# A change to a kernel

A Trainium2 kernel in raw Bass. Each change is traced through the code before it is run; then its result is given, and at the end why.

## The inputs

From the reference program:

~~~python
D_MODEL = 1024
BATCH = 1
SEQ = 256
DEPTH = 4
N_MIXERS = 3
BLOCK = 128
N_BUCKETS = 32
MAX_DISTANCE = 128
N_BIAS_CH = 16
DA_HEADS = 8
DA_QK_DIM = 64
DA_V_DIM = 2 * DA_QK_DIM
SB_HEADS = 16
SB_DIM = D_MODEL // SB_HEADS
SW_Q_HEADS = 16
SW_KV_HEADS = 4
SW_DIM = 64
SW_WINDOW = 128
D_FF = 2752
CONV_W = 3
EPS = 1e-6
NEG = -1e30
N_A = (DEPTH + 2) // 3
N_B = (DEPTH + 1) // 3
N_C = DEPTH // 3
DEPTH_2 = 1
PLE_DIM = 256
D_POOL = 512
POOL_WINDOWS = (2, 4, 8, 16)
N_POOL_GROUPS = len(POOL_WINDOWS)
POOL_GROUP = D_POOL // N_POOL_GROUPS
D_ATTN = D_MODEL - D_POOL
N_HEADS = 8
HEAD_DIM = D_ATTN // N_HEADS
MOBA_BLOCK = 256
MOBA_TOPK = 3
Q_CHUNK = 32
NUM_BUCKETS = 32
D_FF_2 = 2816
CONV_WIDTH = 3
D_IN = D_POOL + 3 * D_ATTN
_drawn_inputs = setup_inputs
def setup_inputs(seed=0):
    out = dict(first_inputs(seed))
    for name, value in second_inputs(seed + 1).items():
        if name != "x":
            out[name + "_2"] = value
    return out
def setup_inputs(seed=0):
    import zlib
    import numpy as np
    out = dict(_drawn_inputs(seed))
    spreads = {}
    factors = {'sw_sinks': 4.085, 'conv_b_2': 5.066}
    for name, (base, spread) in spreads.items():
        noise = np.random.default_rng([zlib.crc32(name.encode()), seed]).standard_normal(out[name].shape)
        drawn = base * np.exp(spread * noise) if base else spread * noise
        out[name] = __import__('jax').numpy.asarray(drawn.astype(out[name].dtype))
    for name, factor in factors.items():
        out[name] = (out[name] * factor).astype(out[name].dtype)
    return out
~~~

## The kernel

This version passes the check below. Parts that the changes do not touch are left out, as marked.

~~~python
from contextlib import ExitStack
import numpy as np
import concourse.bass as bass
import concourse.mybir as mybir
from concourse.alu_op_type import AluOpType as ALU
F32 = mybir.dt.float32
F32R = mybir.dt.float32r
ACT = mybir.ActivationFunctionType
P = 128
S = 256
QB = 128
D = 1024
DT = D // P
FT = 22
RING = 3
# ... lines 16 to 18 left out
CAUSAL = QB + S
# ... lines 20 to 29 left out
STAGES = []
# ... lines 31 to 46 left out
FIRST_WEIGHTS = {}
# ... lines 48 to 60 left out
def build(nc, xT, w_std, params, consts, lam, onehot, tables, pT, out):
    ctx = ExitStack()
    with ctx:
# ... lines 64 to 72 left out
        h_lo = sb("h_lo", [P, DT, S], F32R)
# ... lines 74 to 85 left out
        rstd = sb("rstd", [P, S])
# ... lines 87 to 91 left out
        u_sb = sb("u_sb", [P, 4, S])
# ... lines 93 to 96 left out
        banks = [ctx.enter_context(nc.psum_tensor(f"bank{b}", [P, 2 * S], F32)) for b in range(8)]
        pj = banks[0:3]
        val_bank = banks[3:6]
# ... lines 100 to 106 left out
        used = sem("used")
# ... lines 108 to 133 left out
        first_scaled = sem("first_scaled")
        hf_done = sem("hf_done")
        h_hi_done = sem("h_hi_done")
        h_lo_even = sem("h_lo_even")
        h_lo_odd = sem("h_lo_odd")
# ... lines 139 to 184 left out
        def param(name, k=0, width=1):
            at = PARAM[name] + k
            return par[:, bass.ds(at, width)] if not isinstance(at, int) else par[:, at:at + width]
        def gain_of(app, k):
            if app == 8:
                return both_gains[:, k:k + 1]
# ... lines 191 to 198 stand in the diff
            if app > 8:
                return int(k not in (1, 3, 5))
            return int(app == 0 or k >= 6 or (app % 2 and k % 2))
        def raw_lo_count(app, k):
            e = raw_engine(app, k)
            return sum(raw_engine(a, t) == e for a in range(app + 1) for t in range(DT if a < app else k + 1))
        first_chunk = [c0 for kind, c0, _ in STAGES if kind in ("da", "sb", "sw", "mix", "up")]
# ... lines 206 to 208 left out
        def slot_of(c0, k):
            return (c0 + k) % RING
# ... lines 211 to 214 left out
        def ahead_up(j):
            return min(AHEAD, RING + j // 3)
        def ahead_first(layer, k):
            return min(AHEAD, RING + k // 3) if layer == 0 else AHEAD
# ... lines 219 to 222 left out
        for name, singles in ([("x", False)]
                              + [(f"{k}{l}", k == "down") for l in range(4) for k in ("wo", "down")]
# ... lines 225 to 235 left out
        def vec_copy(t):
            pair = (tmp[0:16, 0:2, :], tmp[0:16, 2:4, :], vtok[0:16, :, :])[t]
            return pair.rearrange("p a b -> p (a b)")[:, 0:NVEC]
# ... lines 239 to 261 left out
        def _(act):
            split = [1]
            def split_to(c):
                for n in range(split[0], min(c + 1, CHUNKS)):
                    if n >= SLOTS:
                        act.wait_ge(used, WEIGHTS[n - SLOTS] + 1)
# ... lines 268 to 272 left out
            def squares(name, j, source=None):
# ... lines 274 to 277 left out
                if source is None:
                    source = x[:, a:b, :].rearrange("p a b -> p (a b)")
                if name == "down3":
                    act.activation(sq[:, n, S:2 * S], source, ACT.Square, scale=root_gain[:, a:a + 1])
                act.activation(sq[:, n, to:end], source, ACT.Square).then_inc(sq_ready, 1)
# ... lines 283 to 287 left out
            def rms(norm):
                act.wait_ge(stat_done, norm + 1)
                chain(act.activation(rstd[:, :], ov[:, 0:S], ACT.Ln, bias=odd[:, 7:8], scale=1.0 / D))
                act.activation(rstd[:, :], rstd[:, :], ACT.Exp, scale=-0.5).then_inc(rstd_done, 1)
            def both_rms(norm):
                act.wait_ge(stat_done, norm + 1)
                chain(act.activation(rstd[:, :], ov[:, S:2 * S], ACT.Ln, bias=odd[:, 6:7], scale=1.0 / D))
                act.activation(rstd[:, :], rstd[:, :], ACT.Exp, scale=-0.5).then_inc(rstd_done, 1)
                chain(act.activation(tmp[:, 0, :], ov[:, 0:S], ACT.Ln, bias=odd[:, 7:8], scale=1.0 / D))
                act.activation(tmp[:, 0, :], tmp[:, 0, :], ACT.Exp, scale=-0.5).then_inc(final_rstd, 1)
            def split_h(app):
                for k in range(DT):
                    act.wait_ge(hf_done, app * DT + k + 1)
# ... lines 301 to 307 stand in the diff
            def load_tables(functions):
                act.add_instruction(mybir.InstLoadActFuncSet(name=nc.get_next_instruction_name(),
                                                             act_func_set_id=functions))
            def exps(s_half, slot, sink):
                act.wait_ge(nmax_ready, s_half + 1)
                if sink:
                    act.wait_ge(sink_shift, sink)
                    act.activation(small[:, slot, 4, :], small[:, slot, 4, :], ACT.Exp)
                for m in range(2):
                    for qb, (a, b) in enumerate(((0, QB), (QB, CAUSAL))):
                        n = 2 * m + qb
                        last = act.activation(prob[:, slot, m, a:b], prob[:, slot, m, a:b], ACT.Exp,
                                              bias=small[:, slot, 1, n:n + 1],
                                              accum_out=small[:, slot, 2, n:n + 1])
                last.then_inc(exp_done, 1)
            def copy_probT(s_half, slot, maps):
                act.wait_ge(trans_done, s_half + 1)
                for m in range(maps):
                    last = act.copy(probT[:, slot, m, :], tp[m][:, 0:CAUSAL])
                last.then_inc(probT_done, 1)
# ... lines 328 to 330 left out
            def head_squares(half, d_half, slot):
                act.wait_ge(pv_done, half + 1)
                act.copy(u_sb[:, slot, :], ov[:, 0:S]).then_inc(head_out, 1)
                act.wait_ge(head_out, d_half + 1)
                act.activation(u_sb[:, 2 + slot, :], u_sb[:, slot, :], ACT.Square).then_inc(head_sq, 1)
            def head_rms(d_half, slot):
                act.wait_ge(head_stat, d_half + 1)
                act.activation(u_sb[:, 2 + slot, :], tp[1][:, 0:S], ACT.Ln, bias=odd[:, 7:8],
                               scale=1.0 / P).then_inc(head_rstd, 1)
                act.wait_ge(head_rstd, d_half * 2 + 1)
                act.activation(u_sb[:, 2 + slot, :], u_sb[:, 2 + slot, :], ACT.Exp, scale=-0.5)\
                   .then_inc(head_rstd, 1)
            def head_high(d_half, slot, tile):
                act.wait_ge(head_norm, d_half + 1)
                act.copy(act_hi[:, tile, :], u_sb[:, slot, :]).then_inc(mix_hi, 1)
            def evac_qk(c, slot, to):
                act.wait_ge(used, c + 1)
                act.mul(proj[:, 2 * to, :], pj[slot][:, 0:S], 0.125)
                act.copy(proj[:, 2 * to + 1, :], pj[slot][:, S:2 * S]).then_inc(bank_free, 1)
            def evac_v(c, slot, half):
                act.wait_ge(used, c + 1)
                if half is not None:
                    act.wait_ge(pv_done, half + 1)
                act.copy(vtok[:, :, :], pj[slot][:, :].rearrange("p (b f) -> p b f", b=2)).then_inc(bank_free, 1)
# ... lines 355 to 385 left out
            prev = "x"
            for kind, c0, n in STAGES:
                if kind in ("da", "sb", "sw", "mix"):
# ... lines 389 to 400 left out
                    if kind == "mix":
                        for k in range(2):
                            if k:
                                act.wait_ge(bank_free, RING + c0 + 1)
                                act.wait_ge(used, c0 + k + 1)
                                act.copy(u_sb[:, 2 * k:2 * k + 2, :].rearrange("p a b -> p (a b)"),
                                         pj[slot_of(c0, k)][:, :]).then_inc(bank_free, 1)
# ... lines 408 to 410 left out
                    if kind in ("da", "mix"):
# ... lines 412 to 414 left out
                        def group(i, more):
# ... lines 416 to 422 left out
                            if not more and not da:
                                act.wait_ge(used, at + 1)
                                for g in range(4):
                                    bank = pj[slot_of(g0, g // 2 * 2)]
# ... lines 427 to 454 left out
                        else:
                            act.wait_ge(bank_free, RING + g0 + 1)
# ... lines 457 to 471 left out
                    elif kind == "sb":
# ... lines 473 to 485 left out
                        def a_exps(b, slot):
                            act.wait_ge(cum_done, b + slot + 1)
                            bank = (sc, tp)[slot]
# ... lines 489 to 511 left out
                        act.wait_ge(bank_free, RING + g0 + 1)
# ... lines 513 to 521 left out
                    else:
                        def evac_q(c, pair):
                            act.wait_ge(used, c + 1)
                            act.mul(proj[:, 2 * pair:2 * pair + 2, :].rearrange("p a b -> p (a b)"),
                                    pj[c % RING][:, :], 0.125).then_inc(bank_free, 1)
                        act.wait_ge(bank_free, RING + c0 + 1)
                        ahead(c0)
                        act.wait_ge(used, c0 + 2)
# ... lines 530 to 549 left out
                elif kind == "wo":
                    name = f"wo{layer}"
                    last_bank = val_bank[slot_of(c0, 3)]
                    def squared(k):
                        if layer < 4:
                            if k == 3:
                                act.wait_ge(x_part, layer + 1)
                            else:
                                act.wait_ge(bank_free, RING + c0 + min(k, 3) + 1)
# ... lines 559 to 562 left out
                        else:
                            act.wait_ge(used, c0 + min(k, 3) + 1)
                        (a, b), _, _ = sum_part(name, k)
                        source = (last_bank[:, 0:S] if k == 4 else
# ... lines 567 to 571 left out
                    def raw(*tiles):
# ... lines 573 to 577 left out
                    raw(0, 1)
                    squared(1)
                    raw(2, 3)
                    squared(2)
                    raw(4, 5)
                    squared(3)
                    raw(6)
                    squared(4)
                    raw(7)
# ... lines 587 to 597 left out
                elif kind == "up":
                    convs = 2 if ffn < 4 else 1
                    def half_step(j, c, slot):
                        act.wait_ge(used, c + 1)
                        act.wait_ge(act_free, j + ffn * FT + 1)
                        at = j * 8 + PARAM["conv"] + ffn * FT * 8
                        act.activation(cgate[:, slot, :], pj[slot][:, 0:S], ACT.Identity, bias=par[:, at + 3:at + 4],
                                       scale=par[:, at + 2:at + 3]).then_inc(conv_init, 2)
                        split_to(weights_of(layer, c) + ahead_up(j))
                        act.wait_ge(bank_free, c + (RING + 1))
                        act.copy(cval[0:HALF, slot, :], cgate[HALF:P, slot, :])
                        act.activation(cgate[0:HALF, slot, :], cgate[0:HALF, slot, :], ACT.Silu).then_inc(gated, 1)
                    def step(j, c, slot, split):
                        if ffn < 4 and isinstance(j, int) and j == FT - 1:
                            half_step(j, c, slot)
                            return
                        n_ = j + ffn * FT
                        act.wait_ge(used, c + 1)
                        act.wait_ge(act_free, n_ + 1)
                        for v in range(convs):
                            bank, to = ((pj, cgate), (val_bank, cval))[v]
# ... lines 619 to 627 stand in the diff
                        act.wait_ge(conv_part, (j * 3 + (ffn * FT * 3 + 3)) if ffn < 4 else (j * 2 + (4 * FT * 3 + 2)))
                        act.activation(cgate[:, slot, :], cgate[:, slot, :],
                                       ACT.Silu if ffn < 4 else ACT.Gelu_apprx_tanh).then_inc(gated, 1)
                    for low in (h_lo_even, h_lo_odd):
                        act.wait_ge(low, (app - 1) * (DT // 2) + 1)
                    for j in range(n):
                        step(j, c0 + j, slot_of(c0, j), lambda: split_to(weights_of(layer, c0 + j) + ahead_up(j)))
                    ffn += 1
                elif kind == "down":
                    load_tables(EXP_AND_LN)
                    name = f"down{layer}"
                    for k in range(DT):
                        if layer < 4:
                            act.wait_ge(bank_free, RING + c0 + k + 1)
                            squares(name, k)
                            raw_high(app, k)
                        else:
                            act.wait_ge(used, c0 + k + 1)
                            squares(name, k, pj[slot_of(c0, k)][:, 0:S])
                            act.copy(tmp[:, k, :], pj[slot_of(c0, k)][:, 0:S]).then_inc(bank_free, 1)
                        split_to(down_weights(c0, k) + AHEAD)
                    if layer == 4:
                        act.wait_ge(p_in, 16)
                        act.copy(act_hi[:, 0:2, :], u_sb[:, 0:2, :]).then_inc(p_hi, 1)
# ... lines 652 to 655 left out
                    else:
                        prev = name
                    layer += 1
                else:
                    for a, b in OUT_TILES:
                        k, t = a // 2, a % 2
                        act.wait_ge(gate_half if a == 6 else used, 1 if a == 6 else c0 + k + 1)
                        act.activation(tmp[:, a:b, :].rearrange("p a b -> p (a b)"),
                                       ov[:, 0:S] if a == 7 else pj[slot_of(c0, k)][:, 0:(b - a) * S], ACT.Sigmoid).then_inc(sig_done, 1)
        @block.vector
        def _(dve):
# ... lines 667 to 678 left out
            def add_squares(name, j):
# ... lines 680 to 692 left out
                    if j == 0:
                        terms = [(sq[:, n, 0:S], sq[:, n, S:2 * S])]
                for k, (a, b) in enumerate(terms):
                    if SUMS[name][0] + before + k:
                        dve.wait_ge(acc_done, SUMS[name][0] + before + k)
                    if j == 0 and is_single(name):
# ... lines 699 to 706 stand in the diff
                                      ALU.subtract).then_inc(h_lo_even, 1)
                for k in range(DT):
                    dve.scalar_tensor_tensor(hf[:, k, :], x[:, k, :], gain_of(app, k), rstd[:, :],
                                             ALU.mult, ALU.mult).then_inc(hf_done, 1)
                    if k % 2 and k > 1:
                        low(k - 3)
                low(DT - 2)
            def raw_low(app, k):
                dve.wait_ge(raw_hi, raw_count(app, k))
                dve.scalar_tensor_tensor(h_lo[:, k, :], x[:, k, :], gain_of(app, k), h_hi[:, k, :].bitcast(F32),
                                         ALU.mult, ALU.subtract).then_inc(raw_lo[1], 1)
            def scaled_first(c, to, factors):
                dve.wait_ge(used, c + 1)
                for t, factor in enumerate(factors):
                    last = dve.scalar_tensor_tensor(to[:, t, :], pj[c % RING][:, t * S:t * S + S], factor,
                                                    rstd[:, :], ALU.mult, ALU.mult)
                last.then_inc(bank_free, 1)
            def take_scores(half, s_half, turn, slot, sink):
# ... lines 725 to 727 left out
                for m in range(2):
                    table = (act_hi, act_lo)[m]
                    for qb, (a, b, keys) in enumerate(((0, QB, QB), (QB, CAUSAL, S))):
                        n = 2 * m + qb
                        bias = table[:, 8 + slot, keys - 1::-1].bitcast(F32)
                        last = dve.tensor_tensor_reduce(prob[:, slot, m, a:b], sc[m][:, a:b],
                                                        bias, 1.0, NEG * 10,
                                                        ALU.add, ALU.max, small[:, slot, 0, n:n + 1])
                last.then_inc(scores_taken, 1)
                dve.wait_ge(scores_taken, s_half + 1)
                if sink is None:
                    dve.tensor_scalar(small[:, slot, 1, :], small[:, slot, 0, :], -1.0, None, ALU.mult)\
                       .then_inc(nmax_ready, 1)
                else:
# ... lines 742 to 746 left out
                    dve.tensor_scalar(small[:, slot, 1, :], small[:, slot, 0, :], -1.0, None, ALU.mult)\
# ... lines 748 to 750 left out
            def divide(s_half, slot, sink, base, lam_col=None):
# ... lines 752 to 762 left out
                if lam_col is None:
                    for m in range(2):
                        for qb, (a, b) in enumerate(spans):
                            n = 2 * m + qb
                            last = dve.tensor_scalar(prob[:, slot, m, a:b], prob[:, slot, m, a:b],
                                                     small[:, slot, 3, n:n + 1], None, ALU.mult)
                else:
# ... lines 770 to 774 left out
                    for qb, (a, b) in enumerate(spans):
                        last = dve.scalar_tensor_tensor(prob[:, slot, 0, a:b], prob[:, slot, 0, a:b],
                                                        small[:, slot, 3, qb:qb + 1], prob[:, slot, 1, a:b],
                                                        ALU.mult, ALU.add)
                last.then_inc(probs_done, 1)
                return done
            def add_normed(gain, signal, after=None):
                def scaled(k):
                    dve.scalar_tensor_tensor(tmp[:, k, :], tmp[:, k, :], param(gain, k),
                                             rstd[:, :], ALU.mult, ALU.mult).then_inc(dve_step, 1)
# ... lines 785 to 797 left out
            def head_normed(d_half, slot, da_layer):
                dve.wait_ge(head_rstd, d_half * 2 + 2)
                dve.scalar_tensor_tensor(u_sb[:, slot, :], u_sb[:, slot, :], odd[:, 4 + da_layer:5 + da_layer],
                                         u_sb[:, 2 + slot, :], ALU.mult, ALU.mult).then_inc(head_norm, 1)
# ... lines 802 to 805 left out
            dve.memset(rstd[:, :], 0.0).then_inc(idle_zero, 1)
# ... lines 807 to 834 left out
            def first_layer():
# ... lines 836 to 846 left out
                for l in range(2):
                    dve.tensor_tensor(odd[:, 2 * l:2 * l + 1], odd[:, 2 * l + 1:2 * l + 2], odd[:, 2 * l:2 * l + 1],
                                      ALU.subtract).then_inc(dve_step, 1)
                    dve.tensor_scalar(odd[:, 4 + l:5 + l], param("subln", l), 1.0 - lambda_init(3 * l), None,
                                      ALU.mult).then_inc(dve_step, 1)
# ... lines 852 to 870 left out
            prev = "x"
            for kind, c0, n in STAGES:
                if kind in ("da", "sb", "sw", "mix"):
# ... lines 874 to 883 left out
                    if kind == "mix":
# ... lines 885 to 888 left out
                        for k in range(DT):
                            last = dve.scalar_tensor_tensor(x[:, k, :], x[:, k, :], param("final_norm", k),
                                                            tmp[:, 0, :], ALU.mult, ALU.mult)
                        last.then_inc(x_final, 1)
                    g0 = c0 + lead
                    if kind in ("da", "mix"):
# ... lines 895 to 899 left out
                        def group(i, more):
# ... lines 901 to 910 left out
                            if not more and not da:
                                dve.wait_ge(pool_hi, 4)
                                for g in range(4):
                                    bank = pj[slot_of(g0, g // 2 * 2)]
                                    last = dve.scalar_tensor_tensor(act_lo[:, g, :], bank[:, g % 2 * S:g % 2 * S + S],
# ... lines 916 to 918 left out
                                last.then_inc(bank_free, 1)
# ... lines 920 to 947 left out
                    elif kind == "sb":
                        def softplus(b, slot):
                            for m in range(2):
                                bank = (sc, tp)[slot]
# ... lines 952 to 993 left out
                elif kind == "wo":
                    name = f"wo{layer}"
                    def added_to_x(k):
# ... lines 997 to 1000 left out
                        else:
                            dve.wait_ge(used, c0 + min(k, 3) + 1)
                        (a, b), _, _ = sum_part(name, k)
                        xk = x[:, a:b, :].rearrange("p a b -> p (a b)")
                        bank = val_bank[slot_of(c0, 3)] if k == 4 else pj[slot_of(c0, k)]
# ... lines 1006 to 1030 left out
                elif kind == "up":
                    def half_step(j, c, slot):
                        at = j * 8 + PARAM["conv"] + ffn * FT * 8
                        dve.wait_ge(conv_init, (j + ffn * FT) * 2 + 2)
                        dve.scalar_tensor_tensor(cgate[:, slot, 1:S], pj[slot][:, 0:S - 1], par[:, at + 1:at + 2],
                                                 cgate[:, slot, 1:S], ALU.mult, ALU.add).then_inc(conv_part, 3)
                        dve.wait_ge(conv_part, (j + ffn * FT) * 3 + 3)
                        dve.scalar_tensor_tensor(cgate[:, slot, 2:S], pj[slot][:, 0:S - 2], par[:, at:at + 1],
                                                 cgate[:, slot, 2:S], ALU.mult, ALU.add).then_inc(bank_free, 1)
                        split_to(weights_of(layer, c) + ahead_up(j))
                        dve.wait_ge(gated, j + ffn * FT + 1)
                        dve.tensor_tensor(cval[0:HALF, slot, :], cgate[0:HALF, slot, :], cval[0:HALF, slot, :],
                                          ALU.mult).then_inc(prod_done, 1)
                    def step(j, c, slot, split):
                        if ffn < 4 and isinstance(j, int) and j == FT - 1:
                            half_step(j, c, slot)
                            return
                        n_ = j + ffn * FT
                        convs = 2 if ffn < 4 else 1
# ... lines 1050 to 1063 stand in the diff
                                to[:, slot, lag:S], source(v)[:, 0:S - lag],
                                par[:, bass.ds(at + (4 * v + 2 - lag), 1)], to[:, slot, lag:S],
                                ALU.mult, ALU.add)
                        for v in range(convs):
                            dve.wait_ge(conv_init, init + (v + 1))
                            tap(v, 1).then_inc(conv_part, 1)
                        dve.wait_ge(conv_part, part + 1)
# ... lines 1071 to 1076 left out
                        if convs == 2:
                            dve.wait_ge(bank_free, c + (RING + 1))
                            dve.tensor_tensor(cval[:, slot, :], cgate[:, slot, :], cval[:, slot, :],
                                              ALU.mult).then_inc(prod_done, 1)
                        else:
                            dve.tensor_tensor(cval[:, slot, :], source(1), cgate[:, slot, :],
                                              ALU.mult).then_inc(bank_free, 1)
                    for j in range(n):
                        step(j, c0 + j, slot_of(c0, j), lambda: split_to(weights_of(layer, c0 + j) + ahead_up(j)))
                    ffn += 1
                elif kind == "down":
                    name = f"down{layer}"
                    for k in range(DT):
                        if layer < 4:
                            dve.wait_ge(used, c0 + k + 1)
                            dve.tensor_tensor(x[:, k, :], pj[slot_of(c0, k)][:, 0:S], x[:, k, :], ALU.add)\
                               .then_inc(x_main, 1)
                            dve.wait_ge(x_main, layer * DT + k + 1)
                            dve.tensor_tensor(x[:, k, :], pj[slot_of(c0, k)][:, S:2 * S], x[:, k, :], ALU.add)\
# ... lines 1096 to 1101 left out
                    if layer == 4:
                        dve.wait_ge(p_hi, 1)
                        dve.tensor_tensor(act_lo[:, 0:2, :], u_sb[:, 0:2, :], act_hi[:, 0:2, :].bitcast(F32),
# ... lines 1105 to 1113 left out
                    else:
                        prev = name
                    layer += 1
                else:
                    for m, (a, b) in enumerate(OUT_TILES):
# ... lines 1119 to 1124 left out
                        dve.wait_ge(bank_free, RING + c0 + m + 1)
                        dve.tensor_tensor(xk, xk, both, ALU.add).then_inc(out_ready, 1)
        @block.gpsimd
        def _(pool):
# ... lines 1129 to 1163 left out
            for kind, c0, n in STAGES:
                if kind in ("da", "sw", "mix"):
                    table = {"da": 0, "sw": 1, "mix": 2}[kind]
                    halves = 4 if kind == "mix" else 8
                    if c0:
                        pool.wait_ge(used, c0)
# ... lines 1170 to 1180 left out
                    if kind == "mix":
                        pool.wait_ge(bank_free, RING + c0 + 2)
                        for g, w in enumerate(WINDOWS):
                            src, k, at = u_sb[:, g, :], 1, 0
                            while k < w:
                                dst = sq[:, 0, at * S:at * S + S]
# ... lines 1187 to 1189 left out
                            dst = sq[:, 1, 0:S]
# ... lines 1191 to 1225 left out
                elif kind == "up":
                    def split_act(j, c, slot):
# ... lines 1228 to 1230 left out
                        else:
                            pool.wait_ge(bank_free, c + (RING + 1))
# ... lines 1233 to 1238 left out
                    with pool.Fori(0, n // RING) as i:
                        for k in range(RING):
                            split_act(i * RING + k, i * RING + (c0 + k), slot_of(c0, k))
                    for j in range(n // RING * RING, n):
                        split_act(j, c0 + j, slot_of(c0, j))
                    ffn += 1
                elif kind == "down":
                    if layer == 4:
                        pool.dma_start(u_sb[:, 0:2, :], pT).then_inc(p_in, 16)
# ... lines 1248 to 1252 left out
        def _(pe):
            def product(dst, weights, moving, start=True, stop=True, shared=False):
                for k, ((wh, wl), (xh, xl)) in enumerate(zip(weights, moving)):
                    first, last = start and k == 0, stop and k == len(weights) - 1
                    pe.matmul(dst, wh, xh, start=first, stop=False, skip_group_check=shared)
                    pe.matmul(dst, wh, xl, start=False, stop=False, skip_group_check=shared)
                    done = pe.matmul(dst, wl, xh, start=False, stop=last, skip_group_check=shared)
                return done
            def wide_product(bank, weights, moving, start, stop):
                for k, ((wh, wl), (xh, pair)) in enumerate(zip(weights, moving)):
                    pe.matmul(bank[:, 0:S], wl, xh, start=start and k == 0, stop=False, skip_group_check=True)
                    done = pe.matmul(bank[:, :], wh, pair, start=False, stop=stop and k == len(weights) - 1,
# ... lines 1265 to 1268 left out
                pe.wait_ge(bank_free, c + 1)
            def w_tile(slot, k, width, at):
                a = k * width + at
                return w_hi[:, slot, a:a + P], w_lo[:, slot, a:a + P]
            def h_tile(k, a=0, b=S):
                return h_hi[:, k, a:b], h_lo[:, k, a:b]
# ... lines 1275 to 1281 stand in the diff
                    if raw == "x" and k == 4:
                        pe.wait_ge(lo_ready, 1)
                    if raw is None:
                        pe.wait_ge(h_hi_done, app * DT + k + 1)
                    else:
                        pe.wait_ge(raw_hi, raw_count(app, k))
                    for n, (dst, operands) in enumerate(sums):
                        (wh, wl), (xh, xl), swap = operands(k)
                        for w in (wh, wl):
                            a, b = (xh, w) if swap else (w, xh)
                            pe.matmul(dst, a, b, start=k == 0 and w is wh and (n == 0 or not shared),
                                      stop=False, skip_group_check=shared)
                    if raw is None:
                        pe.wait_ge(h_lo_odd if k % 2 else h_lo_even, app * (DT // 2) + k // 2 + 1)
                    else:
                        pe.wait_ge(raw_lo[raw_engine(app, k)], raw_lo_count(app, k))
                    for n, (dst, operands) in enumerate(sums):
# ... lines 1299 to 1310 stand in the diff
                else:
# ... lines 1312 to 1318 stand in the diff
                    return
                chunk_ready(c)
                weights = weight_slot(layer, c)
                outputs(weights, 0, pj[slot][:, 0:S])
                outputs(weights, 1, pj[slot][:, S:2 * S]).then_inc(used, 1)
            def project_half(c, slot, tile):
                if tile == 0:
                    chunk_ready(c)
                done = outputs(weight_slot(layer, c), tile, pj[slot][:, tile * S:tile * S + S])
                if tile:
                    done.then_inc(used, 1)
            def out_part(c, slot, tile, a, b, dst=None, start=None):
                if start is None:
                    start = a == 0 and (tile == 0 or dst is not None)
                    if a == 0 and tile == 0:
                        chunk_ready(c)
                done = product(pj[slot][:, tile * S:tile * S + S] if dst is None else dst,
                               [w_tile(weight_slot(layer, c), f, 2 * P, tile * P) for f in range(a, b)],
                               [(act_hi[:, f, :], act_lo[:, f, :]) for f in range(a, b)],
                               start=start, stop=b == DT, shared=True)
                if tile and b == DT:
                    done.then_inc(used, 1)
                return done
            def project_tokens(c, blocks=(0, 1)):
                slot, bank = weight_slot(layer, c), pj[c % RING]
                for b in blocks:
                    done = product(bank[:, b * S:(b + 1) * S],
# ... lines 1346 to 1348 left out
                if blocks[-1] == 1:
                    done.then_inc(used, 1)
# ... lines 1351 to 1403 left out
            prev = "x"
            half = s_half = d_half = ffn = app = layer = 0
            for kind, c0, n in STAGES:
                if kind in ("da", "mix"):
# ... lines 1408 to 1416 left out
                    pe.wait_ge(bank_free, RING + g0 + 1)
# ... lines 1418 to 1428 left out
                    def beside(i, more, k, part):
# ... lines 1430 to 1441 left out
                        elif k == 0:
                            bank = pj[slot_of(g0, (0, 2)[part])]
# ... lines 1444 to 1451 left out
                            if part:
                                done.then_inc(used, 1)
# ... lines 1454 to 1462 left out
                    def group(i, more):
# ... lines 1464 to 1486 left out
                        if more:
                            pe.wait_ge(bank_free, at + (RING + 1))
# ... lines 1489 to 1503 left out
                elif kind == "sb":
                    def sb_scores(b, slot):
                        bank = (sc, tp)[slot]
# ... lines 1507 to 1514 left out
                    def cumulate(b, slot):
                        pe.wait_ge(sp_masked, (b + slot) * 2 + 2)
                        bank = (sc, tp)[slot]
# ... lines 1518 to 1531 left out
                    def group(i, more):
# ... lines 1533 to 1553 left out
                        if more:
                            pe.wait_ge(bank_free, at + (RING + 2))
# ... lines 1556 to 1560 left out
                    pe.wait_ge(bank_free, RING + c0 + 2)
# ... lines 1562 to 1568 left out
                elif kind == "sw":
# ... lines 1570 to 1575 left out
                    pe.wait_ge(bank_free, RING + c0 + 2)
# ... lines 1577 to 1590 left out
                    for j in range(8):
                        q, s = half + j, s_half + j
                        transposes(s, j % 2, 2)
                        if j < 6:
                            pe.wait_ge(bank_free, RING + c0 + (4, 4, 5, 5, 6, 6)[j])
# ... lines 1596 to 1603 left out
                elif kind == "wo":
# ... lines 1605 to 1615 left out
                    if layer == 4:
                        pe.wait_ge(bank_free, RING + c0)
# ... lines 1618 to 1621 left out
                    for t, dst in enumerate((pj[slot][:, 0:S], val_bank[slot][:, 0:S])):
                        done = out_part(c0 + 3, slot, t, 0, DT, dst, start=True)
                        if t == 0:
                            done.then_inc(tile6_done, 1)
                    prev = f"wo{layer}"
                    if layer == 4:
                        statistic(prev)
                        prev = "res_a"
                elif kind == "up":
                    def up(c, k):
                        chunk_ready(c)
                        slot, weights = slot_of(c0, k), weight_slot(layer, c0 + k)
                        outputs(weights, 0, pj[slot][:, 0:S])
                        outputs(weights, 1, val_bank[slot][:, 0:S]).then_inc(used, 1)
# ... lines 1636 to 1642 stand in the diff
                        chunk_ready(c0 + n - 1)
                        outputs(weight_slot(layer, c0 + n - 1), 0, pj[slot_of(c0, n - 1)][:, 0:S]).then_inc(used, 1)
                    else:
                        up(c0 + n - 1, n - 1)
                    app += 1
                elif kind == "down":
                    first = FIRST_WEIGHTS[c0]
                    def down_tile(f, k):
                        n, at = divmod(f * FT + k, UNITS)
                        return w_tile((first + n) % SLOTS, at, P, 0)
                    def down(f, a=0, b=FT):
                        pe.wait_ge(lo_ready, first + (f * FT + b - 1) // UNITS + 1)
                        if a == 0:
                            pe.wait_ge(bank_free, c0 + f + 1)
                        bank = pj[slot_of(c0, f)]
                        weights = [down_tile(f, k) for k in range(a, b)]
                        if layer < 4:
                            hidden = [(act_hi[:, k, :], act_both[:, k, :, :].rearrange("p a b -> p (a b)"))
                                      for k in range(a, b)]
                            done = wide_product(bank, weights, hidden, a == 0, b == FT)
                        else:
                            hidden = [(act_hi[:, k, :], act_lo[:, k, :]) for k in range(a, b)]
                            done = product(bank[:, 0:S], weights, hidden, start=a == 0, stop=b == FT)
                        if b == FT:
                            done.then_inc(used, 1)
# ... lines 1668 to 1670 left out
                    pe.wait_ge(act_free, RING + ffn * FT + early)
                    for f in range(2):
                        down(f, 0, early)
                    pe.wait_ge(act_free, RING + ffn * FT + FT)
# ... lines 1675 to 1678 left out
                    prev = f"down{layer}"
                    if layer == 4:
                        statistic(prev)
                    ffn += 1
                    layer += 1
                else:
# ... lines 1685 to 1695 left out
                    for k in range(n):
                        slot, weights = slot_of(c0, k), weight_slot(layer, c0 + k)
                        chunk_ready(c0 + k)
                        if k == 0:
                            first_outputs(app, [(pj[slot][:, t * S:t * S + S],
                                                 lambda k_, t=t: (w_tile(weight_slot(layer, c0), k_, 2 * P, t * P),
                                                                  h_tile(k_), False))
                                                for t in range(2)]).then_inc(used, 1)
                            continue
                        if k == n - 1:
                            outputs(weights, 0, pj[slot][:, 0:S]).then_inc(gate_half, 1)
                            outputs(weights, 1, ov[:, 0:S]).then_inc(used, 1)
                            continue
                        outputs(weights, 0, pj[slot][:, 0:S])
                        outputs(weights, 1, pj[slot][:, S:2 * S]).then_inc(used, 1)
# ... lines 1711 to 1725 left out
def kernel(**inputs):
# ... lines 1727 to 1739 left out
    def ffn(up, dn, width):
# ... lines 1741 to 1787 left out
    for name, source in (("mix_pre", "g_mix_pre_2"), ("mix_post", "g_mix_post_2"),
                         ("ffn_pre", "g_ffn_pre_2"), ("ffn_post", "g_ffn_post_2")):
# ... lines 1790 to 1825 left out
~~~

## The check

Each version is built for the chip and then run in the instruction-level simulator with its race detector on. The run must end, and the outputs must be finite and agree with the reference within bounds. A version can fail by a data race, a semaphore race, a deadlock, NaN or inf, wrong values, a read of memory that it has not written, or a refusal by the build. The simulator fills memory that was never written with NaN and refuses most reads of bytes that still belong to an earlier tile.

## Change 1, to the kernel above

~~~diff
--- before.py
+++ after.py
@@ -191,8 +191,10 @@
             if app > 8:
                 return param("ffn_pre", k)
             return param(("attn_norm", "ffn_norm")[app % 2], app // 2 * DT + k)
-        def first_scaled_count(ffn, v):
-            return 2 * ffn + v + 1
+        def first_scaled_count(ffn, j, v):
+            return 4 * ffn + 2 * j + v + 1
+        def raw_chunks(app):
+            return 2 if app == 9 or (app < 8 and app % 2) else 1
         def raw_count(app, k):
             return app * DT + k + 1
         def raw_engine(app, k):
@@ -301,7 +303,7 @@
                     if k < DT - 1:
                         act.wait_ge(raw_used, raw_count(app, k) - app)
                     else:
-                        act.wait_ge(used, first_chunk[app] + 1)
+                        act.wait_ge(used, first_chunk[app] + raw_chunks(app))
                     act.copy(h_hi[:, k, :], hf[:, k, :]).then_inc(h_hi_done, 1)
             def raw_high(app, k):
                 act.mul(h_hi[:, k, :], x[:, k, :], gain_of(app, k)).then_inc(raw_hi, 1)
@@ -619,9 +621,9 @@
                             at = j * 8 + (4 * v + PARAM["conv"] + ffn * FT * 8) if ffn < 4 else j * 4 + PARAM["conv2"]
                             def col(k_):
                                 return par[:, bass.ds(at + k_, 1)]
-                            source = u_sb[:, v, :] if isinstance(j, int) and j == 0 else bank[slot][:, 0:S]
-                            if isinstance(j, int) and j == 0:
-                                act.wait_ge(first_scaled, first_scaled_count(ffn, v))
+                            source = u_sb[:, 2 * j + v, :] if j < 2 else bank[slot][:, 0:S]
+                            if j < 2:
+                                act.wait_ge(first_scaled, first_scaled_count(ffn, j, v))
                             act.activation(to[:, slot, :], source, ACT.Identity,
                                            bias=col(3), scale=col(2)).then_inc(conv_init, 1)
                         split()
@@ -699,8 +701,15 @@
                         dve.tensor_copy(total, b).then_inc(acc_done, 1)
                     else:
                         dve.tensor_tensor(total, a, b, ALU.add).then_inc(acc_done, 1)
+            def scaled_up(c, j):
+                dve.wait_ge(used, c + 1)
+                for v, bank in enumerate((pj, val_bank)):
+                    dve.tensor_tensor(u_sb[:, 2 * j + v, :], bank[c % RING][:, 0:S], rstd[:, :],
+                                      ALU.mult).then_inc(first_scaled, 1)
             def normalise(app, norm):
                 dve.wait_ge(rstd_done, norm + 1)
+                if raw_chunks(app) == 2:
+                    scaled_up(first_chunk[app], 0)
                 def low(k):
                     dve.wait_ge(h_hi_done, app * DT + k + 1)
                     dve.tensor_tensor(h_lo[:, k, :], hf[:, k, :], h_hi[:, k, :].bitcast(F32),
@@ -1050,14 +1059,10 @@
                         at = j * 8 + (PARAM["conv"] + ffn * FT * 8) if ffn < 4 else j * 4 + PARAM["conv2"]
                         init = j * 2 + ffn * FT * 2 if ffn < 4 else j + 4 * FT * 2
                         part = j * 3 + ffn * FT * 3 if ffn < 4 else j * 2 + 4 * FT * 3
-                        first = isinstance(j, int) and j == 0
-                        if first:
-                            dve.wait_ge(used, c + 1)
-                            for v, bank in enumerate((pj, val_bank)):
-                                dve.tensor_tensor(u_sb[:, v, :], bank[slot][:, 0:S], rstd[:, :],
-                                                  ALU.mult).then_inc(first_scaled, 1)
+                        if j == 1:
+                            scaled_up(c, 1)
                         def source(v):
-                            return u_sb[:, v, :] if first else (pj, val_bank)[v][slot][:, 0:S]
+                            return u_sb[:, 2 * j + v, :] if j < 2 else (pj, val_bank)[v][slot][:, 0:S]
                         def tap(v, lag):
                             to = (cgate, cval)[v]
                             return dve.scalar_tensor_tensor(
@@ -1275,7 +1280,7 @@
             def outputs(slot, tile, dst):
                 return product(dst, [w_tile(slot, k, 2 * P, tile * P) for k in range(DT)],
                                [h_tile(k) for k in range(DT)])
-            def first_outputs(app, sums, shared=True, raw=None):
+            def first_outputs(app, sums, shared=True, raw=None, last=True):
                 for k in range(DT):
                     if raw == "x" and k == 2:
                         pe.wait_ge(first_lo, 2)
@@ -1299,12 +1304,12 @@
                         (wh, wl), (xh, xl), swap = operands(k)
                         a, b = (xl, wh) if swap else (wh, xl)
                         done = pe.matmul(dst, a, b, start=False, stop=k == DT - 1, skip_group_check=shared)
-                    if raw is not None and k < DT - 1:
+                    if raw is not None and last and k < DT - 1:
                         done.then_inc(raw_used, 1)
-                    if raw is not None and k == (1 if raw[0:2] in ("wo", "do") else 5):
+                    if raw is not None and last and k == (1 if raw[0:2] in ("wo", "do") or raw_chunks(app) == 2 else 5):
                         statistic(raw)
                 return done
-            def pair(c, dsts, app, shared=True, raw=None):
+            def pair(c, dsts, app, shared=True, raw=None, last=True):
                 if raw == "x":
                     pe.wait_ge(first_lo, 1)
                     pe.wait_ge(bank_free, 1)
@@ -1312,7 +1317,7 @@
                     chunk_ready(c)
                 slot = weight_slot(layer, c)
                 first_outputs(app, [(dst, lambda k, t=t: (w_tile(slot, k, 2 * P, t * P), h_tile(k), False))
-                                    for t, dst in enumerate(dsts)], shared, raw).then_inc(used, 1)
+                                    for t, dst in enumerate(dsts)], shared, raw, last).then_inc(used, 1)
             def project(c, slot, app=None, raw=None):
                 if app is not None:
                     pair(c, (pj[slot][:, 0:S], pj[slot][:, S:2 * S]), app, raw=raw)
@@ -1636,7 +1641,7 @@
                     for k in range(2):
                         slot = slot_of(c0, k)
                         pair(c0 + k, (pj[slot][:, 0:S], val_bank[slot][:, 0:S]), app, shared=False,
-                             raw=None if k else prev)
+                             raw=prev, last=k == 1)
                     for k in range(2, n - 1):
                         up(c0 + k, k)
                     if layer < 4:
~~~

### Trace

1. The diff, hunk by hunk.
 - 191: `first_scaled_count` now counts four per feed-forward; the new `raw_chunks` gives 2 for apps 1, 3, 5, 7 and 9, else 1.
 - 301: in `split_h`, the last tile (k=7) waits on `used` for `first_chunk[app] + raw_chunks(app)`.
 - 619: ACT `step` reads `u_sb[:, 2 * j + v, :]` for j = 0 and 1, waiting on `first_scaled`.
 - 699: new DVE `scaled_up`, writing `u_sb` planes 0 to 3 from `pj`/`val_bank` times `rstd`; `normalise` calls it for j=0.
 - 1050: DVE `step` calls `scaled_up(c, 1)`; the taps read `u_sb` for j < 2.
 - 1275, 1299, 1312: `first_outputs` and `pair` gain `last`, which gates `raw_used` and `statistic`; the statistic for app 9 moves from k=5 to k=1.
 - 1636: both leading up chunks are now `raw=prev`, with `last=k == 1`.

2. Counts of `first_scaled`. For ffn 0, `normalise` gives 1 and 2, and step 1 gives 3 and 4. ACT waits for `4 * ffn + 2 * j + v + 1`: 1, 2 at j=0 and 3, 4 at j=1. For ffn 4 the values start at 17. DVE issues both increments for each j even with `convs` = 1, so the total stays four per feed-forward. The counts agree.

3. Is `j < 2` legal if j is a loop register? Both `step` loops on ACT and DVE are `for j in range(n)`, plain Python integers. Only the Pool loop uses `Fori`, and it calls `split_act`. Closed.

4. Operands of `scaled_up`: one input from PSUM (`bank[c % RING][:, 0:S]`), one from SBUF (`rstd`), output in SBUF. The Trainium skill allows a VectorE instruction one tensor input from PSUM. `c % RING` equals `slot_of(c0, j)`, so the bank is the one `pair` wrote. `dve.wait_ge(used, c + 1)` orders the read after the products. Planes 2 and 3 exist, since `u_sb` is `[P, 4, S]`.

5. Does DVE read `u_sb` too soon after its own write? `tap(v, 1)` waits on `conv_init`, which ACT raises after waiting for `first_scaled` on that plane. For `convs` = 1, `source(1)` has no direct `first_scaled` wait. However, a tap issued after that write raises `conv_part`, DVE waits for it, and the skill gives VectorE as a strict FIFO. No fault is established there.

6. Overwriting the raw operands. In an up stage `raw_used` rises only in chunk 1, seven times per app, for k = 0 to 6. `split_h` waits for `raw_count(app, k) - app` = 7·app + k + 1. For app 1 that is 8 to 14, against seven increments from app 0 and seven from app 1. For k=7, `used` must reach `first_chunk[app] + 2`, the end of the second raw chunk. Matmuls complete in program order, so the two raw chunks have finished with tile k when ACT replaces `h_hi[:, k, :]`. `low(k)` waits on `h_hi_done`, so `h_lo` is covered too. The two raw chunks themselves are protected.

7. Does the moved statistic stop the engines? PE runs all of chunk 0, then k = 0 and 1 of chunk 1, then `statistic(raw)`; ACT's `rms` waits on `stat_done`, and DVE's `normalise` waits on `rstd_done`. Chunk 0 is finished by then, so `used` ≥ `c0 + 1` inside `scaled_up` is met. Chunk 1 now needs its split weights before the statistic; how far the wo stage splits ahead is in lines left out. That point stays open and carries no finding.

8. Who now waits for the normalised `h_hi` and `h_lo`? The only printed PE waits for these in an up stage are in `first_outputs`: `if raw is None: pe.wait_ge(h_hi_done, app * DT + k + 1)` and `pe.wait_ge(h_lo_odd if k % 2 else h_lo_even, ...)`. Before the change, chunk 1 had `raw=None if k else prev`, so it took all eight pairs of waits, and every later chunk stood behind them in PE order. Now both calls pass `raw=prev`, and take `raw_hi` and `raw_lo` waits instead.

9. Does chunk 2 have a wait of its own? It runs `up(c0 + k, k)`: `chunk_ready(c)`, then `outputs(weights, 0, pj[slot][:, 0:S])`. `outputs` calls `product` with `[h_tile(k) for k in range(DT)]`, and `product` issues matmuls with no wait. `h_tile` returns slices of `h_hi` and `h_lo`. `chunk_ready` ends in `pe.wait_ge(bank_free, c + 1)`; for c = c0+2 this is met once chunk c0−1, the last wo chunk, is freed. That happens as x is summed, before normalisation.

10. Could the readiness of the weights order it instead? The first lines of `chunk_ready` are left out. A wait there on split weights would cover the normalisation only if part of chunk 2's weights were split after `normalise` or `split_h`. Step 0 splits up to `weights_of(layer, c0) + ahead_up(0)`, at most three ahead, so chunk 3; whether chunk 2 is already split by then is not printed. Nothing shown makes that wait stand for `h_hi_done` or `h_lo_*`.

11. A concrete trip, app 1. PE ends chunk 1's k=7 raw product, raises `used`, and goes on to chunk 2. At that moment ACT may still be in `rms`: the statistic sits after k=1, followed by two activations, then `hf` on DVE, then eight copies into `h_hi`. For k=7, ACT even waits for `used` = `c0 + 2`, so `act.copy(h_hi[:, 7, :], hf[:, 7, :])` can start only after PE has ended chunk 1. PE's read of `h_hi[:, 7, :]` and this write have no printed order between them; the same holds for DVE's `h_lo[:, 7, :]`, which comes later still.

12. What would be read? Either raw x·gain or the normalised values, and chunk 2 is not scaled by `rstd` afterwards, because `source` uses `u_sb` only for j < 2. Values would be wrong as well, but the unordered write and read of the same SBUF bytes come first, and the race detector is on.

13. Weighing: the counters, the `u_sb` planes and the raw buffers close. The removed `raw=None` chunk carried the only printed PE waits for the normalised activations, and no printed wait replaces them before chunk 2. The forecast is a data race on `h_hi` and `h_lo` between the PE matmuls of chunk 2 and the ACT and DVE writes, in the first up stage. The remaining doubt is the left-out split schedule of step 10, and the less likely stall of step 7.

Verdict before the run: it fails with a data race (chance of passing: 8 in 100).

### Result

The version failed with a data race.

~~~text
RaceCondition: Single-core race (core 0)
READ(h_lo) without proper synchronization with prior op WRITE(h_lo) which is Pool instruction #40, but this READ is only synchronized with Pool instructions through #39.
Prior Instruction I-6340 :  PL TensorTensor wait:S[h_hi_done]>=10 out=[dt.float32r@h_lo_set+256:[[2048, 128], [1, 256]]] in=[dt.float32@tmp_set+1280:[[3072, 128], [1, 256]], dt.float32@h_hi_set+256:[[2048, 128], [1, 256]]] op=AluOpType.subtract  update:S[h_lo_odd]++1
Current Instruction I-8264 :  PE Matmult out=[dt.float32@bank0_set:[[512, 128], [1, 256]]] in=[dt.float32r@h_lo_set+256:[[2048, 128], [1, 256]], dt.float32r@w_hi_set+6400:[[10240, 128], [1, 128]]] start_tensor_calc=False stop_tensor_calc=False tile_size=(128, 128) tile_position=(0, 0) 
~~~

## Trying a fix

Steps 8 to 11 found it. `h_lo_set+256` is tile 1: I-8264 on PE reads it while I-6340, after `h_hi_done` 10, writes it and raises `h_lo_odd`. The writer is Pool, not DVE as step 11 had it. Repair: all three waits before chunk 2.

~~~diff
--- before.py
+++ after.py
@@ -1643,4 +1643,7 @@
                         pair(c0 + k, (pj[slot][:, 0:S], val_bank[slot][:, 0:S]), app, shared=False,
                              raw=prev, last=k == 1)
+                    pe.wait_ge(h_hi_done, (app + 1) * DT)
+                    for low in (h_lo_even, h_lo_odd):
+                        pe.wait_ge(low, (app + 1) * (DT // 2))
                     for k in range(2, n - 1):
                         up(c0 + k, k)
~~~

The totals are what `first_outputs` demands at k = 6 and 7, so every normalised tile is written before chunk 2. No cycle appears in printed lines: `split_h` needs only `first_chunk[app] + 2`, which PE raises beforehand, and `scaled_up` needs the chunk before. Later chunks follow in PE order. What remains is the moved statistic of app 9, or a left-out reader of `u_sb` planes 2 and 3. A pass is likelier than not. Chance of passing: 80 in 100.

The patched version passed the check.

The run confirms the missing order as the fault in the simulator; the patched version was not run on a chip. The patch cures it and keeps both raw chunks, but chunk 2's first matmul needs tile 0 alone, so the overlap with the other tiles' normalisation is given up. The forecast's "`split_h` needs only `first_chunk[app] + 2`" is false: it also waits on `hf_done` and `raw_used`. Those waits brought no deadlock.

## Why change 1 failed

The rule is from the overview page of the Trainium skill: engines synchronise only through semaphores. Before the change, chunk 1 had `raw=None` and waited for each normalised tile itself, and the later chunks stood behind it in PE order. A chip could read old raw remainders and compute wrong values (not run).

The trace in hindsight. The forecast held, and its cause is the real one. Steps 8 and 9 decided it.

Step 11's "DVE's `h_lo[:, 7, :]`" is false: DVE's `low` runs for 0, 2, 4 and 6, and odd tiles belong to `h_lo_odd`, which Pool raises. Step 13's "ACT and DVE writes" misses that writer. Step 6's "so `h_lo` is covered too" follows from `low` for even tiles only; Pool's write waits on `h_hi_done` as well, as the message shows.

Step 10 rested on left-out lines. The patched version's pass closes step 7's stall doubt in the simulator.

To carry over. When a chunk that waits for rewritten tiles is switched to the earlier contents, check which chunk now first reads the rewritten tiles, and that each read is ordered, by its own wait or an earlier one, after the write of that tile, whichever engine makes it; here DVE writes the even remainders and Pool the odd ones.
